# A change to a kernel

A Trainium2 kernel in Tile. Each change is traced through the code before it is run; then its result is given, and at the end why.

## The inputs

From the reference program:

~~~python
D_MODEL = 1024
BATCH = 1
SEQ = 512
DEPTH = 2
GRID_W = 64
CTX_LEN = 256
EPS = 1e-6
N_Q_HEADS = 8
N_KV_HEADS = 2
HEAD_DIM = 64
Q_PER_KV = N_Q_HEADS // N_KV_HEADS
ATTN_WIDTH = N_Q_HEADS * HEAD_DIM
KV_WIDTH = N_KV_HEADS * HEAD_DIM
Q_BLOCK = 128
ROPE_THETA = 10000.0
POOL_WINDOWS = (2, 4, 8, 16)
POOL_GROUP = 128
POOL_WIDTH = POOL_GROUP * len(POOL_WINDOWS)
SG_GROUPS = 4
SG_GROUP_WIDTH = 128
SG_CHUNK = 128
SG_WIDTH = SG_GROUPS * SG_GROUP_WIDTH
CONV_WIDTH = 512
CONV_K = 3
EVEN_IN = ATTN_WIDTH + 2 * KV_WIDTH + POOL_WIDTH
ODD_IN = 2 * SG_WIDTH + 3 * CONV_WIDTH
MIX_WIDTH = ATTN_WIDTH + POOL_WIDTH
N_GROUPS = 4
EXPERTS_PER_GROUP = 4
N_EXPERTS = N_GROUPS * EXPERTS_PER_GROUP
TOP_K = 2
D_EXPERT = 256
kernel_name = 'hybrid_diffusion_attn_pool_sgmlp_conv_hmoe'
~~~

The reference program's inputs, by name, type and shape:

~~~text
x: float32 [1, 512, 1024]
c: float32 [1, 1024]
ctx: float32 [1, 256, 1024]
c_ctx: float32 [1024]
mod_w: float32 [2, 1024, 6144]
mod_b: float32 [2, 6144]
norm1_g: float32 [2, 1024]
norm2_g: float32 [2, 1024]
even_w_in: float32 [1, 1024, 1280]
q_gain: float32 [1, 64]
k_gain: float32 [1, 64]
pool_w: float32 [1, 4, 128, 128]
pool_scale: float32 [1, 512]
even_w_out: float32 [1, 1024, 1024]
odd_w_in: float32 [1, 1024, 2560]
sg_gain: float32 [1, 4, 128]
sg_w: float32 [1, 4, 128, 128]
sg_b: float32 [1, 4, 128]
conv_w: float32 [1, 3, 1, 512]
odd_w_out: float32 [1, 1024, 1024]
router_g_w: float32 [2, 1024, 4]
router_g_b: float32 [2, 4]
router_e_w: float32 [2, 1024, 16]
router_e_b: float32 [2, 16]
w_gate: float32 [2, 16, 1024, 256]
w_up: float32 [2, 16, 1024, 256]
w_down: float32 [2, 16, 256, 1024]
~~~

## The kernel

This version passes the check below. Parts that the changes do not touch are left out, as marked.

~~~python
from contextlib import ExitStack
import numpy as np
import concourse.bass as bass
import concourse.bacc as bacc
import concourse.tile as tile
from concourse import mybir
from concourse.bass_utils import run_bass_kernel_spmd
F32 = mybir.dt.float32
F32R = mybir.dt.float32r
BF16 = mybir.dt.bfloat16
I32 = mybir.dt.int32
AF = mybir.ActivationFunctionType
# ... lines 13 to 15 left out
ENG = mybir.EngineType
D = 1024
SEQ = 512
CTX = 256
NT = SEQ // 128
KT = D // 128
# ... lines 22 to 25 left out
NE = 16
DE = 256
# ... lines 28 to 31 left out
HALF = D // 2
ORD = [4 * (u % 4) + u // 4 for u in range(NE)]
# ... lines 34 to 46 left out
def shape_constants():
# ... lines 48 to 58 left out
    rows = (pos // 64).astype(np.float32)[:, None] * inv
    cols = (pos % 64).astype(np.float32)[:, None] * inv
    rc = np.concatenate([np.cos(rows), np.cos(rows), np.cos(cols), np.cos(cols)], 1).astype(np.float32)
    rs = np.concatenate([-np.sin(rows), np.sin(rows), -np.sin(cols), np.sin(cols)], 1).astype(np.float32)
# ... lines 63 to 104 left out
def lay_out(i):
# ... lines 106 to 134 left out
    gu = np.stack([f["w_gate"], f["w_up"]], 3)
    gu = gu.reshape(2, NE, 2, 4, 128, 2, 2, DE // 2).transpose(0, 1, 2, 4, 3, 6, 5, 7)
    out["wgu"] = np.ascontiguousarray(gu).reshape(2 * NE * 2 * 128, 4 * 2 * DE)
# ... lines 138 to 141 left out
WE, WR, WS = (32, 20), (0, 0, 20), (12, 24)
# ... lines 143 to 151 left out
AH, G2, G3 = 3, 2, 4
PL = SEQ + 16
class Builder:
# ... lines 155 to 171 left out
    def pool(self, es, name, bufs=1, **kw):
        return es.enter_context(self.tc.tile_pool(name=name, bufs=bufs, reuse_waits="tile", **kw))
# ... lines 174 to 185 left out
    def layer(self, l):
        with ExitStack() as mx:
# ... lines 188 to 191 left out
            with es:
                self.raw2 = self.pool(es, f"raw2_{l}", bufs=RAW2, side="right")
                self.R = self.pool(es, f"rt{l}", side="right")
# ... lines 195 to 201 left out
    def fill(self, n=1):
        while n > 0 and self.fillers:
            try:
                next(self.fillers[0])
                n -= 1
            except StopIteration:
                self.fillers.pop(0)
# ... lines 209 to 217 left out
    def raw_any(self, src):
# ... lines 219 to 233 left out
        if GATE <= self.nraw <= RAW1 + RAW2 + RAW3 + 2:
            self.tc.add_manual_dep(self.last_load, self.gather[1].name,
# ... lines 236 to 238 left out
    def split(self, src):
# ... lines 240 to 242 left out
        self.last_hi = nc.scalar.copy(hi, src).ins
        nc.vector.tensor_tensor(lo, src, hi.bitcast(F32), op=ALU.subtract)
        return hi, lo
    def split_to(self, hi, lo, src):
        nc = self.nc
        nc.scalar.copy(hi, src)
# ... lines 249 to 282 left out
    def setup(self):
# ... lines 284 to 301 left out
        self.s1 = [k.tile([128, KT, 2], F32, name=f"s1_{l}") for l in range(2)]
        self.sh1 = [k.tile([128, KT, 2], F32, name=f"sh1_{l}") for l in range(2)]
        self.recI = k.tile([128, NT, 2], BF16, name="recI")
        for t in range(NT):
            nc.gpsimd.memset(self.recI[:, t, 0:1], 256.0 * t - OOB)
# ... lines 307 to 310 left out
        self.gather = {}
# ... lines 312 to 314 left out
    def table(self, func):
        t = self.sm.tile([128, 1], F32, name="tbl", bufs=1)
        self.nc.scalar.activation(t, self.ident[:, 0:1], func)
    def warm(self, n, after=None, sync=False, out=None):
        kind = mybir.DependencyClass.Sync if sync else mybir.DependencyClass.NoSync
        for _ in range(n):
            m = self.nc.tensor.matmul(self.ada if out is None else out, self.ones_b, self.ones_b[:, None, :].to_broadcast([128, 4, 128]),
                                      start=True, stop=True).ins
            if after is not None:
                self.tc.add_manual_dep(m, after.name, mybir.DependencyInfo(kind, mybir.DependencyReason.DATA),
                                       reason="clock")
                after = None
# ... lines 327 to 340 left out
    def front_end(self, l, fq):
# ... lines 342 to 344 left out
        nc.scalar.copy(row, self.ada[:, :256])
# ... lines 346 to 351 left out
        for m in range(M):
            nc.vector.tensor_tensor(self.s1[l][:, fs, m], cp[:, :, 1, m], col("bsc"), op=ALU.add)
            nc.vector.scalar_tensor_tensor(self.s1[l][:, fs, m], self.s1[l][:, fs, m], 1.0, col("n1"),
                                           op0=ALU.add, op1=ALU.mult)
            nc.vector.tensor_tensor(self.sh1[l][:, fs, m], cp[:, :, 0, m], col("bsh"), op=ALU.add)
    def ahead(self, loads, n=2):
# ... lines 358 to 363 left out
    def adaln_front(self, l):
        loads = [lambda n=n: self.raw(self.i["modw"][l, 0, n]) for n in range(8)]
        for n, w in self.ahead(loads):
# ... lines 367 to 370 left out
    def adaln_back(self, l):
# ... lines 372 to 374 left out
        for n, w in self.ahead(loads):
# ... lines 376 to 387 left out
    def router_parts(self, l, row, j0):
# ... lines 389 to 394 left out
        if j0 == 0:
            nc.vector.tensor_tensor(rw, rw, cp[:, :, :, None].to_broadcast([128, 2, 4, 20]), op=ALU.mult)
# ... lines 397 to 400 left out
        for kt in range(KT):
            nc.tensor.matmul(ps, col[:, kt // 4, kt % 4:kt % 4 + 1].to_broadcast([128, 128]), rw[:, kt // 4, kt % 4],
                             start=(kt == 0), stop=(kt == KT - 1))
        nc.vector.tensor_tensor(self.cb[l], ps, self.V("rb", 20 * l, 20 * l + 20), op=ALU.add)
    def adaln_back_dve(self, l):
        nc = self.nc
        scv = self.sc.rearrange("p (k m) -> p k m", m=2)
        steps = [(G, hf, kp) for G in (1, 2) for hf in range(2) for kp in range(4)]
        def load(G, hf, kp):
            src = self.i["modw"][l, G, 2 * kp:2 * kp + 2, :, hf * 1024:(hf + 1) * 1024]
            return self.raw(src.rearrange("k p n -> p k n")).rearrange("p (k n) -> p k n", k=2)
        def finish(G, hf, acc):
            for j in range(2):
                r = 32 * (2 * hf + j)
                nc.tensor.matmul(self.ada[r:r + 1], self.C("iota", 1, 2), acc[:, j * 512:(j + 1) * 512],
                                 start=True, stop=True, tile_position=(0, r))
            if hf == 0:
                nc.gpsimd.dma_start(self.modb.rearrange("(j r) n -> j r n", r=32)[:, 0], self.i["modb"][l, G - 1])
            if hf:
# ... lines 420 to 425 left out
        for n, w in self.ahead([lambda a=a: load(*a) for a in steps], AHD):
            G, hf, kp = steps[n]
            if kp == 0:
                acc = self.ad.tile([128, 1024], F32, name="acc", bufs=2)
            for k in range(2):
                s = scv[:, 2 * kp + k, 0:1]
                if kp == k == 0:
                    nc.scalar.activation(acc, w[:, k], AF.Copy, scale=s)
                else:
                    nc.vector.scalar_tensor_tensor(acc, w[:, k], s, acc, op0=ALU.mult, op1=ALU.add)
            if kp == 3:
                late.append((n + LAG, (G, hf, acc)))
            if late and late[0][0] <= n:
                finish(*late.pop(0)[1])
            yield
        for _ in range(LAG):
            yield
        while late:
            finish(*late.pop(0)[1])
# ... lines 445 to 455 left out
    def bcasts(self, eng=None):
        for nm in ("g1", "s2", "sh2"):
            self.bcast(nm, self.bcp, eng)
    def bcast(self, nm, pool, eng=None):
        t = pool.tile([128, D], F32, name="bc_" + nm)
        G, j = {"g1": (0, 0), "sh2": (0, 2), "s2": (1, 0)}[nm]
        src = self.rowd[self.l, G:G + 1, j:j + 2].rearrange("a j n -> a (j n)")
        (eng or self.nc.gpsimd).dma_start(t, src.to_broadcast([128, D]))
# ... lines 464 to 473 left out
    def normed(self, srcs, pool):
        ss = [self.row_ss(s, pool) for s in srcs]
        rs = [self.sm.tile([128, 1], F32, name="rstd", bufs=4) for _ in srcs]
# ... lines 477 to 479 left out
        for _ in range(4):
            link(next(steps[0]))
        for t in range(len(srcs)):
            for _ in range(4):
                link(next(steps[t]))
                if t + 1 < len(srcs):
                    link(next(steps[t + 1]))
# ... lines 487 to 490 left out
    def mod_T(self, xns, l, m, hi, lo, kt, ps, tmp, act=False, after=None):
# ... lines 492 to 495 left out
        s, b = self.s1[l][:, kt, m:m + 1], self.sh1[l][:, kt, m:m + 1]
        a = nc.scalar.activation(hi[:, kt, :], ps, AF.Identity, bias=b, scale=s).ins
# ... lines 498 to 500 left out
        if act:
            nc.scalar.activation(full, ps, AF.Identity, bias=b, scale=s)
# ... lines 503 to 518 left out
    def dense_tok(self, raws, aT, pp, toks=range(NT)):
# ... lines 520 to 529 left out
    def dense_feat(self, raws, aT, pp):
        outs = [pp.tile([128, 512], F32, name="acc", bufs=self.nacc) for _ in range(4)]
# ... lines 532 to 542 left out
    def rope_tables(self, T, n):
        a = T.tile([128, NT, HD], F32, name=f"ra_{n}")
        b = T.tile([128, NT, HD], F32, name=f"rb_{n}")
        for d, c, g in ((a, "rc", n + "g"), (b, "rs", n + "gs")):
            self.nc.gpsimd.tensor_tensor(d, self.C(c).rearrange("p (t d) -> p t d", t=NT),
                                         self.V(g)[:, None, :].to_broadcast([128, NT, HD]), op=ALU.mult)
        return a, b
    def even_mixer(self):
        nc, tc, i = self.nc, self.tc, self.i
        with ExitStack() as es:
# ... lines 553 to 558 left out
            with ExitStack() as e1:
# ... lines 560 to 565 left out
                qs = [pp.tile([128, 512], F32, name="acc", bufs=4) for _ in range(NT)]
                with ExitStack() as e2:
# ... lines 568 to 570 left out
                    with ExitStack() as e3:
# ... lines 572 to 580 left out
                        with tc.issue_after(self.last_sq):
                            nc.scalar.dma_start(self.cst, i["cst"][:, C_FIRST:])
                            self.table(AF.Exp)
                        nc.gpsimd.tensor_copy(self.tri_b, self.C("tri"))
                        nc.gpsimd.tensor_scalar(self.recI[:, :, 1], self.C("pcol").to_broadcast([128, NT]), 2.0, None, op0=ALU.mult)
# ... lines 586 to 598 left out
                        self.warm(WS[0], self.x_load[1], True, qs[3])
# ... lines 600 to 602 left out
                        self.warm(WS[1], None, True, qs[3])
                        for f in range(4):
# ... lines 605 to 611 left out
                            else:
                                rk = self.rope_kv(kv, NT, 2, kT, vst, pp, K)
                                next(rk)
                            for k4, h, l in self.chunk(wq[f // 2], f % 2, 4):
                                kt = 4 * (f // 2) + k4
# ... lines 617 to 619 left out
                    for t in range(NT):
                        nc.scalar.copy(qsb[:, t], qs[t])
# ... lines 622 to 625 left out
                    ps = [pp.tile([128, 512], F32, name="acc", bufs=4) for _ in range(4)]
                    def pproj(c, c2):
                        for k4, h, l in self.chunk(wp[c], c2, 4):
                            kt = 4 * c + k4
# ... lines 630 to 642 left out
                    for t in range(2):
                        r = self.row_rstd(cx[:, t], Q, "rp_s", 2)
                        nc.scalar.activation(cx[:, t], cx[:, t], AF.Copy, scale=r)
# ... lines 646 to 657 left out
                    next(rc)
                    rq = self.rope_q(qsb, qtab, qT, pp, Q)
                    next(rq)
                    pproj(1, 0)
                    self.fill(2)
                    next(rk, None)
                    rc.send((None, Q))
                    next(rc, None)
                    for _ in range(4):
                        next(rq)
                    pproj(1, 1)
                    self.fill(2)
                    for _ in rq:
                        pass
                    pT = []
                    for g in range(4):
# ... lines 674 to 677 left out
                        nc.scalar.copy(pt[:, o + 8:o + 8 + SEQ], ps[g])
# ... lines 679 to 683 left out
    def rms_rope(self, xn, nt, nh, tab, T):
        nc = self.nc
        bh = lambda v: v[:, :, None, :].to_broadcast([128, nt, nh, v.shape[-1]])
# ... lines 687 to 695 left out
    def rope_q(self, qsb, tab, qT, pp, T):
# ... lines 697 to 705 left out
        for t in range(NT):
            x = qsb[:, t].rearrange("p (o h d) -> p o h d", o=1, h=NH)
            nc.vector.tensor_tensor(x, x, r[:, None, t * NH:(t + 1) * NH, None].to_broadcast([128, 1, NH, HD]), op=ALU.mult)
# ... lines 709 to 715 left out
            for g in range(2):
# ... lines 717 to 720 left out
                nc.vector.tensor_copy(q, ps) if g else nc.scalar.copy(q, ps)
            yield
    def rope_kv(self, kv, nt, kc0, kT, vst, pp, K):
# ... lines 724 to 732 left out
        nc.vector.tensor_tensor(xn, k, r.rearrange("p (t h) -> p t h", h=2)[:, :, :, None].to_broadcast([128, nt, 2, HD]), op=ALU.mult)
        self.split_to(vst[:, kc0:kc0 + nt, :, 0:HD], vst[:, kc0:kc0 + nt, :, HD:], v)
        tab, T = yield
        if tab is None:
            nc.gpsimd.tensor_tensor(xn, xn, self.V("kg")[:, None, None, :].to_broadcast([128, nt, 2, HD]), op=ALU.mult)
# ... lines 738 to 742 left out
        for t0 in range(0, nt, 2):
            st = self.wsp.tile([128, 1024], F32R, name="wl").rearrange("p (t h q a d) -> p t h q a d", t=2, h=2, q=2, a=2)
            xt = x[:, t0:t0 + 2]
            for dd in range(2):
                nc.scalar.copy(st[:, :, :, 0, dd], xt)
                nc.vector.tensor_tensor(st[:, :, :, 1, dd], xt, st[:, :, :, 0, dd].bitcast(F32), op=ALU.subtract)
            for t in range(2):
# ... lines 750 to 754 left out
                nc.scalar.copy(kT[:, :, :, kc * 128:(kc + 1) * 128], ps)
    def attn(self, qT, kT, vst, pT):
        nc = self.nc
        with ExitStack() as e1:
            pp = self.opp = self.pool(self.mx, "at_ps", space=PSUM)
            S = self.pool(e1, "at_s", bufs=2)
            st = {}
            def scores(h, t):
                sp = pp.tile([128, 1024], F32, name="sp", bufs=2)
                kv = h // 4
                for a, b in ((0, 512), (512, NKEY)):
                    for p in range(2):
                        nc.tensor.matmul(sp[:, a:b], qT[:, h, t * 128:(t + 1) * 128], kT[:, kv, p, a:b],
                                         start=(p == 0), stop=(p == 1))
                mx = self.sm.tile([128, 1], F32, name="mx", bufs=4)
                st["last"] = nc.vector.tensor_reduce(mx, sp[:, :NKEY], axis=AX.X, op=ALU.max).ins
                nb = self.sm.tile([128, 1], F32, name="nb", bufs=4)
                nc.vector.tensor_scalar(nb, mx, -0.125, None, op0=ALU.mult)
                pe = S.tile([128, NKEY], F32, name="pe")
                if t % 2 == 0:
                    st["sm", h, t // 2] = self.sm.tile([128, 2], F32, name="psum", bufs=4)
                nc.scalar.activation(pe, sp[:, :NKEY], AF.Exp, bias=nb, scale=0.125,
                                     accum_out=st["sm", h, t // 2][:, t % 2:t % 2 + 1])
                st["pe", h, t] = pe
            def transp(h, t):
                pe = st.pop(("pe", h, t))
                if t % 2 == 0:
                    st["p", h, t // 2] = tuple(S.tile([128, NKC, 256], F32R, name=n) for n in ("ph", "pl"))
# ... lines 783 to 791 left out
            def values(h, tt):
                kv = h // 4
                ph, pl = st.pop(("p", h, tt))
# ... lines 795 to 798 left out
                os = S.tile([128, 256], F32, name="os")
                nc.scalar.copy(os, po[:, :256])
                ri = self.sm.tile([128, 2], F32, name="ri", bufs=4)
                nc.vector.reciprocal(ri, st.pop(("sm", h, tt)))
# ... lines 803 to 805 left out
                if h % 2 == 0:
                    st["otm"] = S.tile([128, 2, 2, HD], F32, name="otm")
                otm = st["otm"]
                nc.vector.tensor_tensor(otm[:, :, h % 2], ov, ri[:, :, None].to_broadcast([128, 2, HD]), op=ALU.mult)
# ... lines 810 to 817 left out
            for j in range(n + 3):
# ... lines 819 to 831 left out
                if j in (19, 22, 25, 28):
                    self.pooling((j - 19) // 3, pT, poolw, pp, st["last"])
        self.fill_all()
    def pooling(self, g, pT, poolw, pp, after):
# ... lines 836 to 845 left out
        with self.tc.issue_after(after):
# ... lines 847 to 858 left out
        nc.scalar.activation(self.mixpool[:, 0, g], ps, AF.Copy, scale=s)
        nc.vector.scalar_tensor_tensor(self.mixpool[:, 1, g], ps, s, self.mixpool[:, 0, g].bitcast(F32),
                                       op0=ALU.mult, op1=ALU.subtract)
    def odd_mixer(self):
        nc, tc, i = self.nc, self.tc, self.i
        with ExitStack() as e1:
# ... lines 865 to 876 left out
            if WE[0]:
                self.warm(WE[0])
                self.warm(WE[1], self.h_load, True)
# ... lines 880 to 886 left out
            with tc.issue_after(self.last_sq):
                self.table(AF.Exp)
            sgw = T.tile([128, 512], F32, name="sgw")
            sgbt = T.tile([128, 512], F32, name="sgb")
            with tc.issue_after(self.last_sq):
# ... lines 892 to 902 left out
            for t in range(NT):
                v = T.tile([128, 4, 128], F32, name="vn", bufs=NT)
                nc.vector.tensor_tensor(v, vs[t].rearrange("p (g c) -> p g c", g=4),
                                        r[:, 4 * t:4 * t + 4, None].to_broadcast([128, 4, 128]), op=ALU.mult)
# ... lines 907 to 910 left out
            for g in range(4):
# ... lines 912 to 914 left out
                nc.vector.scalar_tensor_tensor(sT[:, g].rearrange("p (n c) -> p n c", n=4), ps, self.V("sgg", g, g + 1),
                                               sgb[:, g, None, :].to_broadcast([128, 4, 128]), op0=ALU.mult, op1=ALU.add)
# ... lines 917 to 919 left out
            for g in range(4):
                nc.scalar.copy(z[:, g, 1:1 + SEQ], hs[g])
# ... lines 922 to 926 left out
            for g in range(4):
                zc = T.tile([128, SEQ], F32, name="zc", bufs=2)
                nc.scalar.activation(zc, z[:, g, 0:SEQ], AF.Copy, scale=cw[:, 0, g:g + 1])
# ... lines 930 to 940 left out
    def op_acc(self):
        t = self.opp.tile([128, 1024], F32, name="sp", bufs=2)
        return [t[:, 0:512], t[:, 512:1024]]
    def op_load(self, wname, half):
        ws = {c: self.raw(self.i[wname][half, c]) for c in (1, 0)}
        return [lambda c=c, c2=c2: [(4 * c + k, h, lo) for k, h, lo in self.chunk(ws[c], c2, 4)] for c, c2 in self.ORDER]
# ... lines 947 to 956 left out
    def out_proj(self, wname, l):
        nc, tc = self.nc, self.tc
        R = self.R
        self.td = self.dr.tile([2 * SEQ, HALF], F32, name=f"td{l}")
        self.acc = self.out.rearrange("s (h d) -> (s h) d", h=2) if l == 1 else self.dr.tile([2 * SEQ, HALF], F32, name="hd")
# ... lines 962 to 966 left out
        g2 = self.bc["g2"] = R.tile([128, HALF], F32, name="bc_g2")
        for j in range(2):
            (nc.scalar if G2Q else nc.gpsimd).dma_start(g2[64 * j:64 * j + 64], self.rowd[l, 1, 2 + j:3 + j].to_broadcast([64, HALF]))
# ... lines 970 to 973 left out
        with ExitStack() as es:
            S = self.pool(es, f"op{l}")
# ... lines 976 to 980 left out
            def logits(src, half, dst):
                ps = pp.tile([128, 512], F32, name="tp", bufs=2).rearrange("p (k n) -> p k n", k=4)
                for k4 in range(4):
                    nc.tensor.transpose(ps[:, k4], src[:, k4 * 128:(k4 + 1) * 128], self.ident)
                tT = S.tile([128, 4, 128], F32, name="tT", bufs=2)
                nc.scalar.copy(tT, ps)
                def products():
                    for k4 in range(4):
                        kt = 4 * half + k4
                        m = nc.tensor.matmul(dst, tT[:, k4], rw[:, kt], start=False, stop=(kt == KT - 1),
# ... lines 991 to 993 left out
            def scaled(t, half):
                cs = slice(half * 512, (half + 1) * 512)
                if not half:
                    us[t] = S.tile([128, D], F32, name="u", bufs=3)
                return nc.vector.tensor_tensor(us[t][:, cs], self.h[:, t, cs], self.bc["s2"][:, cs], op=ALU.mult).ins
            def update(y, t, half):
                cs = slice(half * 512, (half + 1) * 512)
                z = S.tile([128, 512], F32, name="yo", bufs=2)
                nc.vector.tensor_tensor(z, y, self.bc["g1"][:, cs], op=ALU.mult)
                (nc.gpsimd if half == 0 else nc.vector).tensor_tensor(self.h[:, t, cs], self.h[:, t, cs], z, op=ALU.add)
                last = scaled(t, half) if half or t < 2 else None
                junk = S.tile([128, 512], BF16, name="junk")
                nc.scalar.activation(junk, self.h[:, t, cs], AF.Square, accum_out=ssq[:, half, t:t + 1])
                if half:
                    nc.scalar.dma_start(accv[t], self.h[:, t])
                return last
# ... lines 1010 to 1024 left out
            def store(t, r, cut=0, q=None):
# ... lines 1026 to 1028 left out
                if cut < D:
                    nc.scalar.activation(u[:, cut:], u[:, cut:], AF.Copy, scale=r)
# ... lines 1031 to 1038 left out
            for t in range(2):
                update(y0[t], t, 0)
            ya = self.op_acc()
            for n in range(4):
                chs.append(w1[n]())
                proj(ya, chs[n], (0, 1), 4, 3)
                if n < 2:
                    update(y0[2 + n], 2 + n, 0)
                if parts:
                    parts.pop(0)()
                parts.append(tr(n, 0))
            for t in (0, 1):
                update(ya[t], t, 1)
            yb = [None, None] + self.op_acc()
            late = []
            for n in (3, 2, 1, 0):
# ... lines 1055 to 1059 left out
                if n == 3:
                    parts.pop(0)()
                    parts += [tr(0, 1), tr(1, 1)]
                    ra = rstd(0)
                if n == 2:
                    parts.pop(0)()
                    parts.pop(0)()
# ... lines 1067 to 1071 left out
            for t in (2, 3):
                for ch in late:
                    proj(yb, ch, (t,), 2, 5)
                if t == 2:
                    last = update(yb[t], t, 1)
                else:
                    with tc.issue_after(last):
                        update(yb[t], t, 1)
                m = tr(t, 1)()
                rb[t], last_rs = rstd1(t)
                if t == 2:
                    with tc.issue_after(last):
                        scaled(3, 0)
                store(t, rb[t], CUT[t - 2], nc.scalar if t - 2 in SQ else None)
            self.warm(WR[0], m)
            with tc.issue_after(last_rs):
                for t in (2, 3):
                    lgs(t, rb[t])
    def moe(self, l):
        nc = self.nc
        with ExitStack() as es:
            R = self.R = self.pool(es, f"mt{l}")
            self.raw3 = self.pool(es, f"raw3_{l}", bufs=RAW3) if RAW3 else None
            self.nraw = 0
            self.gbuf = [R.tile([128, 2, HALF], F32, name=f"gath{j}") for j in range(GB)]
# ... lines 1097 to 1104 stand in the diff
                accv = self.acc.rearrange("(t p h) d -> t p (h d)", p=128, h=2)
                for t in range(NT):
                    ld = nc.sync.dma_start(self.h[:, t], accv[t]).ins
                    self.behind_adds(ld)
                    if not t:
                        self.h_load = ld
    def route(self, R, pp):
        nc = self.nc
        v = nc.vector
        T3 = lambda nm: R.tile([128, NT, 4], F32, name=nm)
        T2 = lambda nm: R.tile([128, NT], F32, name=nm)
        T4 = lambda nm, dt=F32: R.tile([128, NT, 4, 4], dt, name=nm)
        f = lambda z: z.rearrange("p t g e -> p t (g e)")
# ... lines 1118 to 1124 stand in the diff
            n = 4 - d
            last = 5 * (n - 1) + 1
            v.tensor_tensor(bt[:, :, d:d + last:5], e[:, :, d:4], e[:, :, 0:n], op=ALU.is_gt)
            v.tensor_tensor(bt[:, :, 4 * d:4 * d + last:5], e[:, :, 0:n], e[:, :, d:4], op=ALU.is_ge)
        rk = R.tile([128, NT, 5, 4], F32, name="rk")
        v.tensor_reduce(rk.rearrange("p t g e -> p (t g) e"), bt.rearrange("p a (i j) -> p a i j", j=4), axis=AX.X, op=ALU.add)
        ohg = T3("ohg")
        v.tensor_scalar(ohg, rk[:, :, 0], 0.0, None, op0=ALU.is_equal)
        re = rk[:, :, 1:5]
        gb = ohg[:, :, :, None].to_broadcast([128, NT, 4, 4])
        Ab, E1, E2 = T4("Ab", BF16), T4("E1"), T4("E2")
        v.scalar_tensor_tensor(Ab, re, 1.5, gb, op0=ALU.is_lt, op1=ALU.mult)
        A = f(Ab)
        pos = pp.tile([128, 512], F32, name="hp")[:, :(NT + 1) * NE].rearrange("p (t e) -> p t e", e=NE)
        for t in range(NT + 1):
            for s in range(t):
# ... lines 1141 to 1143 left out
        pa = R.tile([128, NT, NE], F32, name="pa")
        v.tensor_tensor(pa, pos[:, 0:NT], A, op=ALU.mult)
        cnt = R.tile([128, NE], F32, name="cnt")
        v.tensor_copy(cnt, pos[:, NT])
        self.warm(WR[1], m.ins)
        yield pa, rec, cnt
# ... lines 1150 to 1159 left out
        v.tensor_tensor(eg, g, gmx[:, :, None].to_broadcast([128, NT, 4]), op=ALU.subtract)
# ... lines 1161 to 1176 left out
        v.tensor_copy(rec[:, :, :, 2], tE(f(Wt)))
        v.tensor_tensor(wr, tE(f(Wt)), rec[:, :, :, 2], op=ALU.subtract)
        v.tensor_copy(rec[:, :, :, 3], wr)
        v.tensor_tensor(wq, wr, rec[:, :, :, 3], op=ALU.subtract)
        v.tensor_copy(rec[:, :, :, 4], wq)
        yield
    def route_extra(self, R, tb):
        nc, v = self.nc, self.nc.vector
        cnt = tb["cnt"]
# ... lines 1186 to 1188 left out
        for th in (256.0, 384.0):
            v.tensor_scalar(tmp, cnt, th, None, op0=ALU.is_gt)
# ... lines 1191 to 1200 left out
        xid = self.C("xid")[:, :, None].to_broadcast([128, NX, NE])
        v.tensor_tensor(selx, cb[:, None, 0:NE].to_broadcast([128, NX, NE]), xid, op=ALU.is_le)
        v.tensor_tensor(selt, cb[:, None, 1:NE + 1].to_broadcast([128, NX, NE]), xid, op=ALU.is_gt)
        v.tensor_tensor(selx, selx, selt, op=ALU.mult)
        off = R.tile([128, NX, NE], F32, name="off")
        v.tensor_tensor(off, xid, cb[:, None, 0:NE].to_broadcast([128, NX, NE]), op=ALU.subtract)
        v.tensor_scalar(off, off, -128.0, -128.0, op0=ALU.mult, op1=ALU.add)
        xe = R.tile([128, NX], F32, name="xe")
        v.tensor_tensor(selt, selx, self.C("iota", 0, NE)[:, None, :].to_broadcast([128, NX, NE]), op=ALU.mult)
# ... lines 1210 to 1212 left out
        tb.update(selx=selx, off=off, xe=xe, nx=nx)
    def onehot(self, pos, b, pool):
        oh = pool.tile([128, NT, 2, 64], BF16, name="oh", bufs=4)
        io = self.C("iota", 1 + 64 * b, 65 + 64 * b)
        self.nc.vector.tensor_tensor(oh, io[:, None, None, :].to_broadcast([128, NT, 2, 64]),
                                     pos[:, :, None, None].to_broadcast([128, NT, 2, 64]), op=ALU.is_equal)
        return oh.rearrange("p t h s -> p t (h s)")
    def slots(self, oh, rec, ps, ids=True):
        n = ps.shape[-1]
        if ids:
            self.nc.tensor.matmul(ps, self.tri_b, self.oob[:, :n], start=True, stop=False)
        for t in range(NT):
            m = self.nc.tensor.matmul(ps, oh[:, t], rec[:, t], start=(t == 0 and not ids), stop=(t == NT - 1))
        return m.ins
    def decode_idx(self, ps, n, R, tag):
        idx = R.tile([128, n], I32, name="idx" + tag)
        with self.nc.allow_low_precision(reason="integers"):
            return idx, self.nc.vector.tensor_reduce(idx, ps[:, :, 0:2], axis=AX.X, op=ALU.add).ins
    def decode_w(self, ps, n, R, tag):
        w = R.tile([128, n], F32, name="w" + tag)
        self.nc.vector.tensor_reduce(w, ps, axis=AX.X, op=ALU.add)
        return w
    def experts(self, l, es):
        nc, tc = self.nc, self.tc
        R = self.R
        S = self.pool(es, f"mo{l}", bufs=2)
        pp = self.pool(es, f"mop{l}", space=PSUM)
        rt = self.route(R, pp)
        pa, rec, cnt = next(rt)
# ... lines 1242 to 1285 stand in the diff
            le = l * NE + ORD[u]
            ws = [self.raw_any(gui[(le * 2 + c) * 128:(le * 2 + c + 1) * 128]) for c in range(2)]
            ws.append(self.raw_any(dni[le * 128:(le + 1) * 128]))
            return ws
        def counts():
            c = R.tile([1, NE], I32, name="cnti")
            nc.vector.tensor_copy(c.rearrange("p (a b) -> p a b", a=4), cnt[0:1].rearrange("p (b a) -> p a b", a=4))
            regs = []
            for u in range(0, NE, 4):
                _, r = nc.values_load_multi_w_load_instructions(
                    c[0:1, u:u + 4], engines=[ENG.PE, ENG.Activation, ENG.DVE], min_val=0, max_val=SEQ,
                    skip_runtime_bounds_check_because="numbers of tokens")
                regs += r
            return regs
# ... lines 1300 to 1365 stand in the diff
    def rows(self, u, k, idx):
        self.gather[u] = self.nc.gpsimd.indirect_dma_start(out=self.gbuf[u % len(self.gbuf)][:, k], out_offset=None,
                                                           in_=self.td,
                                                           in_offset=bass.IndirectOffsetOnAxis(ap=idx, axis=0),
                                                           bounds_check=2 * SEQ - 1, oob_is_err=False).ins
    def unit_t(self, u, k, S, pp):
        nc = self.nc
        g = self.gbuf[u % len(self.gbuf)]
        tp = pp.tile([128, 4, 128], F32, name="tp", bufs=2)
        for c in range(4):
            nc.tensor.transpose(tp[:, c], g[:, k, c * 128:(c + 1) * 128], self.ident)
        tf = S.tile([128, 4, 128], F32, name="tf", bufs=3)
        nc.scalar.copy(tf[:, 0:2], tp[:, 0:2])
        nc.vector.tensor_copy(tf[:, 2:4], tp[:, 2:4])
# ... lines 1380 to 1398 stand in the diff
        nc.scalar.copy(hf, hp)
        return hf
    def down(self, hf, u, k, w, ws, pp):
        nc = self.nc
        yp = pp.tile([128, HALF], F32, name="yp", bufs=2)
        for j in range(2):
            for c in range(2):
                nc.tensor.matmul(yp[64 * c:64 * c + 64], hf[:, 64 * j:64 * j + 64],
                                 ws[2][:, j * 1024 + c * 512:j * 1024 + c * 512 + 512],
                                 start=(j == 0), stop=(j == 1), tile_position=(0, 64 * c), skip_group_check=True)
        nc.vector.scalar_tensor_tensor(self.ys[u % len(self.ys)][:, k], yp, w, self.bc["g2"], op0=ALU.mult, op1=ALU.mult)
    def add_rows(self, u, k, idx, after=None):
        tc = self.tc
        s = self.nc.gpsimd.indirect_dma_start(out=self.acc, out_offset=bass.IndirectOffsetOnAxis(ap=idx, axis=0),
                                              in_=self.ys[u % len(self.ys)][:, k], in_offset=None,
                                              bounds_check=2 * SEQ - 1, oob_is_err=False, compute_op=ALU.add).ins
        if after is not None:
            tc.add_manual_dep(s, after.name, mybir.DependencyInfo(mybir.DependencyClass.NoSync, mybir.DependencyReason.DATA),
                              reason="gathers first")
        if u < NE:
            g = u % 4
            for (v, kk), o in self.added.items():
                if v == u or v % 4 != g:
                    tc.declare_no_dep(s, o.name, reason="other rows")
                else:
                    self.wait_for(s, o)
        else:
            self.behind_adds(s)
        self.added[u, k] = s
    def wait_for(self, ins, before):
        self.tc.add_manual_dep(ins, before.name,
                               mybir.DependencyInfo(mybir.DependencyClass.Sync, mybir.DependencyReason.DATA),
                               reason="the same rows")
# ... lines 1432 to 1434 left out
    def extra_tables(self, l, x, tb, S, pp, tag):
        nc, v = self.nc, self.nc.vector
        R = self.R
        px = R.tile([128, NT, NE], F32, name="px")
        v.tensor_tensor(px, tb["pa"], tb["off"][:, x, None, :].to_broadcast([128, NT, NE]), op=ALU.add)
        v.tensor_tensor(px, px, tb["selx"][:, x, None, :].to_broadcast([128, NT, NE]), op=ALU.mult)
        pos = R.tile([128, NT], F32, name="posx")
        v.tensor_reduce(pos, px, axis=AX.X, op=ALU.add)
        rx = R.tile([128, NT, 3, NE], F32, name="rx")
        v.tensor_tensor(rx, tb["rec"][:, :, :, 2:5].rearrange("p e t c -> p t c e"),
                        tb["selx"][:, x, None, None, :].to_broadcast([128, NT, 3, NE]), op=ALU.mult)
        rr = R.tile([128, NT, 3], F32, name="rr")
        v.tensor_reduce(rr, rx, axis=AX.X, op=ALU.add)
        rb = R.tile([128, NT, 5], BF16, name="rrb")
        v.tensor_copy(rb[:, :, 2:5], rr)
        v.tensor_copy(rb[:, :, 0:2], self.recI)
        sp = pp.tile([128, 512], F32, name="hp")[:, :10].rearrange("p (e c) -> p e c", c=5)
        for k in range(2):
            self.slots(self.onehot(pos, k, S), rb, sp[:, k])
        idx, _ = self.decode_idx(sp, 2, R, "x" + tag)
        w = self.decode_w(sp[:, :, 2:5], 2, R, "x" + tag)
        wi = R.tile([128, 3], F32, name="wif")
        pc = self.C("pcol")
        for c in range(3):
            m, o = (256.0, l * NE * 256 + c * 128) if c < 2 else (128.0, l * NE * 128)
            v.scalar_tensor_tensor(wi[:, c:c + 1], tb["xe"][:, x:x + 1], m, pc, op0=ALU.mult, op1=ALU.add)
            v.tensor_scalar(wi[:, c:c + 1], wi[:, c:c + 1], float(o), None, op0=ALU.add)
        wii = R.tile([128, 3], I32, name="wii" + tag)
        v.tensor_copy(wii, wi)
        def load():
            ws = []
            for c in range(3):
                t = self.raw2.tile([128, 2048], F32, name="raw")
                src = self.i["wgu"] if c < 2 else self.i["wdn"]
                nc.gpsimd.indirect_dma_start(out=t, out_offset=None, in_=src,
                                             in_offset=bass.IndirectOffsetOnAxis(ap=wii[:, c:c + 1], axis=0),
                                             bounds_check=src.shape[0] - 1, oob_is_err=False)
                ws.append(t)
            return ws
        return [idx[:, k:k + 1] for k in range(2)], [w[:, k:k + 1] for k in range(2)], load
    def extras(self, l, tb, S, pp, x0):
        nc, tc = self.nc, self.tc
        _, regs = nc.values_load_multi_w_load_instructions(
            tb["nx"][0:1, 0:1], engines=list(mybir.ALL_ENGINES), min_val=0, max_val=NX,
            skip_runtime_bounds_check_because="the number of further blocks")
        with ExitStack() as es:
            for x in range(x0, NX):
                es.enter_context(tc.If(regs[0] > x))
                ids, w, load = self.extra_tables(l, x, tb, S, pp, "d")
                ws = load()
                for k in range(2):
                    self.rows(NE + x, k, ids[k])
                    gu = self.gu_new(pp)
# ... lines 1488 to 1494 stand in the diff
def kernel(**inputs):
    arrays = lay_out(inputs)
    nc = bacc.Bacc("TRN2", target_bir_lowering=False, num_devices=1)
    ins = {n: nc.dram_tensor(n, arrays[n].shape, mybir.dt.from_np(arrays[n].dtype), kind="ExternalInput").ap()
           for n in NAMES}
    out = nc.dram_tensor("out", (SEQ, D), F32, kind="ExternalOutput").ap()
    with tile.TileContext(nc) as tc:
        Builder(tc, ins, out).build()
    r = run_bass_kernel_spmd(nc, [{n: arrays[n] for n in NAMES}], core_ids=[0])
    return r.results[0]["out"].reshape(1, SEQ, D)
~~~

## The check

Each version is built for the chip and then run in the instruction-level simulator with its race detector on. The run must end, and the outputs must be finite and agree with the reference within bounds. A version can fail by a data race, a semaphore race, a deadlock, NaN or inf, wrong values, a read of memory that it has not written, or a refusal by the build. The simulator fills memory that was never written with NaN and refuses most reads of bytes that still belong to an earlier tile. Tile gives a tile its slot at its first write; tiles of one tag take their slots in the order in which the code first writes them, while other ready work may be reordered; a deadlock over slots is found when the kernel is built.

## Change 1, to the kernel above

~~~diff
--- before.py
+++ after.py
@@ -1097,8 +1097,6 @@
             for g in self.gbuf:
                 nc.scalar.activation(g.rearrange("p b d -> p (b d)"), self.h[:, 0], AF.Copy, scale=0.0)
             self.ys = [R.tile([128, 2, HALF], F32, name=f"ys{j}") for j in range(YS)]
-            for y in self.ys:
-                nc.gpsimd.memset(y, 0.0)
             self.added = {}
             self.experts(l, es)
             if l == 0:
@@ -1118,7 +1116,7 @@
         bE = lambda ap: ap[:, :, None].to_broadcast([128, NT, NE])
         tE = lambda z: z.rearrange("p t e -> p e t")
         rec = R.tile([128, NE, NT, 5], BF16, name="rec")
-        nc.gpsimd.tensor_copy(rec[:, :, :, 0:2], self.recI[:, None].to_broadcast([128, NE, NT, 2]))
+        nc.scalar.copy(rec[:, :, :, 0:2], self.recI[:, None].to_broadcast([128, NE, NT, 2]))
         bt = self.bt
         e = self.lg.rearrange("p t (g e) -> p (t g) e", e=4)
         for d in range(1, 4):
@@ -1242,44 +1240,46 @@
         tb = dict(pa=pa, rec=rec, cnt=cnt)
         gui, dni = self.i["wgu"], self.i["wdn"]
         ids, ws_, th, ws, gu, nrows = {}, {}, {}, {}, {}, {}
-        def table(n):
-            return pp.tile([128, 512], F32, name="hp")[:, :n * 10].rearrange("p (e c) -> p e c", c=5)
-        def group(a, b):
-            sp = table(b - a)
-            for u in range(a, b):
-                for k in range(2):
-                    self.slots(self.onehot(pa[:, :, ORD[u]], k, S), rec[:, ORD[u]], sp[:, 2 * (u - a) + k])
-            n = 2 * (b - a)
-            idx, _ = self.decode_idx(sp, n, R, str(a))
-            w = self.decode_w(sp[:, :, 2:5], n, R, str(a))
-            for u in range(a, b):
-                for k in range(2):
-                    j = 2 * (u - a) + k
-                    ids[u, k], ws_[u, k] = idx[:, j:j + 1], w[:, j:j + 1]
+        def table():
+            return pp.tile([128, 512], F32, name="hp")[:, :20].rearrange("p (e c) -> p e c", c=5)
+        pairs = [(u, k) for u in range(2) for k in range(2)]
+        ohs = {}
+        def onehots(a):
+            for u, k in pairs:
+                ohs[a + u, k] = self.onehot(pa[:, :, ORD[a + u]], k, S)
+        def group(a):
+            sp = table()
+            for u, k in pairs:
+                self.slots(ohs.pop((a + u, k)), rec[:, ORD[a + u]], sp[:, 2 * u + k])
+            idx, _ = self.decode_idx(sp, 4, R, str(a))
+            w = self.decode_w(sp[:, :, 2:5], 4, R, str(a))
+            for u, k in pairs:
+                j = 2 * u + k
+                ids[a + u, k], ws_[a + u, k] = idx[:, j:j + 1], w[:, j:j + 1]
         def first_group():
-            sp = table(2)
-            ohs = {}
-            for k in range(2):
-                for u in range(2):
+            sp = table()
+            order = [(0, 0), (1, 0), (0, 1), (1, 1)]
+            for n in range(5):
+                if n < 4:
+                    u, k = order[n]
+                    ohs[u, k] = self.onehot(pa[:, :, ORD[u]], k, S)
+                if n:
+                    u, k = order[n - 1]
                     j = 2 * u + k
-                    ohs[u, k] = oh = self.onehot(pa[:, :, ORD[u]], k, S)
-                    m = self.slots(oh, rec[:, ORD[u], :, 0:2], sp[:, j, 0:2])
+                    m = self.slots(ohs[u, k], rec[:, ORD[u], :, 0:2], sp[:, j, 0:2])
                     ids[u, k], last = self.decode_idx(sp[:, j:j + 1], 1, R, f"f{j}")
                     self.rows(u, k, ids[u, k])
-                    if k == 0 and u:
-                        self.warm(WR[2], m)
-                        th.update({(n, 0): self.unit_t(n, 0, S, pp) for n in range(2)})
-            with tc.issue_after(last):
-                next(rt)
+            self.warm(WR[2], m)
+            next(rt)
             for u in range(2):
-                for k in range(2):
-                    j = 2 * u + k
-                    self.slots(ohs[u, k], rec[:, ORD[u], :, 2:5], sp[:, j, 2:5], False)
+                th[u, 0] = self.unit_t(u, 0, S, pp)
+            return sp, last
+        def first_weights(sp):
+            for u, k in pairs:
+                self.slots(ohs.pop((u, k)), rec[:, ORD[u], :, 2:5], sp[:, 2 * u + k, 2:5], False)
             w = self.decode_w(sp[:, :, 2:5], 4, R, "f")
-            for u in range(2):
-                for k in range(2):
-                    ws_[u, k] = w[:, 2 * u + k:2 * u + k + 1]
-            return last
+            for u, k in pairs:
+                ws_[u, k] = w[:, 2 * u + k:2 * u + k + 1]
         def load(u):
             if u >= NE:
                 return xload[u - NE]()
@@ -1300,66 +1300,72 @@
         nst = STRAIGHT[l]
         n = NE + nst
         xload = {}
-        last = first_group()
-        ahead = 2
-        ws[0] = load(0)
-        with tc.issue_after(last):
+        with tc.manual_schedule(engines={ENG.PE, ENG.Activation, ENG.DVE}):
+            sp, last = first_group()
+            ahead = 2
+            ws[0] = load(0)
             gu[0] = self.gu_new(pp)
-            self.gu_half(gu[0], th[0, 0], ws[0], 0)
-            self.gu_half(gu[0], th.pop((0, 0)), ws[0], 1)
-        for u in range(n):
-            if u + 1 < n:
-                ws[u + 1] = load(u + 1)
-            if u == 0:
-                with tc.issue_after(last):
-                    regs = counts()
-                group(2, 6)
-            if u == G2:
-                group(6, 10)
-            if u == G3:
-                group(10, 16)
-            if u == 5:
-                with tc.issue_after(last):
+            for c in range(2):
+                self.gu_half(gu[0], th[0, 0], ws[0], c)
+            th.pop((0, 0))
+            first_weights(sp)
+            onehots(2)
+            regs = counts()
+            for u in range(n):
+                if u + 1 < n:
+                    ws[u + 1] = load(u + 1)
+                sg = self.gated(gu[u], S)
+                if u % 2 == 0 and u + 2 < NE:
+                    group(u + 2)
+                if u == 6:
+                    for x in range(nst):
+                        (ids[NE + x, 0], ids[NE + x, 1]), (ws_[NE + x, 0], ws_[NE + x, 1]), xload[x] = self.extra_tables(l, x, tb, S, pp, str(x))
+                while ahead < min(n, u + AH + 1) and (ahead, 0) in ids:
+                    for k in range(2):
+                        self.rows(ahead, k, ids[ahead, k])
+                    ahead += 1
+                if u + 2 < n:
+                    th[u + 2, 0] = self.unit_t(u + 2, 0, S, pp)
+                more = u + 1 < n
+                if more:
+                    gu[u + 1] = self.gu_new(pp)
+                    self.gu_half(gu[u + 1], th[u + 1, 0], ws[u + 1], 0, 0, 2)
+                hf = self.hidden(sg, S, pp)
+                if more:
+                    self.gu_half(gu[u + 1], th[u + 1, 0], ws[u + 1], 0, 2, 4)
+                gu.pop(u)
+                def one():
+                    self.down(hf, u, 0, ws_[u, 0], ws[u], pp)
+                def rest(a, b):
+                    if more:
+                        self.gu_half(gu[u + 1], th[u + 1, 0], ws[u + 1], 1, a, b)
+                def both():
+                    t1 = self.unit_t(u, 1, S, pp)
+                    one()
+                    g1 = self.gu_new(pp)
+                    for c in range(2):
+                        self.gu_half(g1, t1, ws[u], c)
+                    s1 = self.gated(g1, S)
+                    rest(0, 2)
+                    h1 = self.hidden(s1, S, pp)
+                    rest(2, 4)
+                    self.down(h1, u, 1, ws_[u, 1], ws[u], pp)
+                if u < NE:
+                    with tc.If(regs[u] > 64) as cmp:
+                        both()
+                    with cmp.Else():
+                        one()
+                        rest(0, 4)
+                else:
+                    both()
+                th.pop((u + 1, 0), None)
+                ws.pop(u)
+                for k in range(2):
+                    self.add_rows(u, k, ids[u, k], self.gather[ahead - 1])
+                if u % 2 == 0 and u + 4 < NE:
+                    onehots(u + 4)
+                if u == 4:
                     self.route_extra(R, tb)
-            if u == 6:
-                for x in range(nst):
-                    (ids[NE + x, 0], ids[NE + x, 1]), (ws_[NE + x, 0], ws_[NE + x, 1]), xload[x] = self.extra_tables(l, x, tb, S, pp, str(x))
-            while ahead < min(n, u + AH + 1):
-                for k in range(2):
-                    self.rows(ahead, k, ids[ahead, k])
-                ahead += 1
-            if u + 2 < n:
-                th[u + 2, 0] = self.unit_t(u + 2, 0, S, pp)
-            if u + 1 < n:
-                gu[u + 1] = self.gu_new(pp)
-                self.gu_half(gu[u + 1], th[u + 1, 0], ws[u + 1], 0)
-            hf = self.hidden(gu.pop(u), S, pp)
-            def rest():
-                if u + 1 < n:
-                    self.gu_half(gu[u + 1], th[u + 1, 0], ws[u + 1], 1)
-            def one():
-                self.down(hf, u, 0, ws_[u, 0], ws[u], pp)
-            def both():
-                t1 = self.unit_t(u, 1, S, pp)
-                one()
-                g1 = self.gu_new(pp)
-                self.gu_half(g1, t1, ws[u], 0)
-                self.gu_half(g1, t1, ws[u], 1)
-                rest()
-                h1 = self.hidden(g1, S, pp)
-                self.down(h1, u, 1, ws_[u, 1], ws[u], pp)
-            if u < NE:
-                with tc.If(regs[u] > 64) as cmp:
-                    both()
-                with cmp.Else():
-                    one()
-                    rest()
-            else:
-                both()
-            th.pop((u + 1, 0), None)
-            ws.pop(u)
-            for k in range(2):
-                self.add_rows(u, k, ids[u, k], self.gather[ahead - 1])
         if l == 0:
             self.pre = [self.raws("wodd", g) for g in (1, 2)]
         self.extras(l, tb, S, pp, nst)
@@ -1380,19 +1386,22 @@
         return tf
     def gu_new(self, pp):
         return pp.tile([128, DE], F32, name="gu", bufs=2)
-    def gu_half(self, gu, tf, ws, c):
-        for k4 in range(4):
+    def gu_half(self, gu, tf, ws, c, a=0, b=4):
+        for k4 in range(a, b):
             for j in range(2):
                 self.nc.tensor.matmul(gu[64 * j:64 * j + 64], tf[:, k4, 64 * c:64 * c + 64],
                                       ws[c][:, k4 * 512 + j * 256:k4 * 512 + j * 256 + 256],
                                       start=(c == k4 == 0), stop=(c == 1 and k4 == 3), tile_position=(0, 64 * j),
                                       skip_group_check=True)
-    def hidden(self, gu, S, pp):
+    def gated(self, gu, S):
         nc = self.nc
         sg = S.tile([128, 128], F32, name="sg")
         nc.scalar.activation(sg, gu[:, 0:128], AF.Silu)
         hm = S.tile([128, 128], F32, name="hm")
         nc.vector.tensor_tensor(hm, gu[:, 128:256], sg, op=ALU.mult)
+        return hm
+    def hidden(self, hm, S, pp):
+        nc = self.nc
         hp = pp.tile([128, 512], F32, name="hp")[:, :128]
         nc.tensor.transpose(hp, hm, self.ident)
         hf = S.tile([128, 128], F32, name="hf")
@@ -1488,7 +1497,7 @@
                     tf = self.unit_t(NE + x, k, S, pp)
                     for c in range(2):
                         self.gu_half(gu, tf, ws, c)
-                    self.down(self.hidden(gu, S, pp), NE + x, k, w[k], ws, pp)
+                    self.down(self.hidden(self.gated(gu, S), S, pp), NE + x, k, w[k], ws, pp)
                     self.add_rows(NE + x, k, ids[k])
 NAMES = ["x", "ctx", "cst", "vec", "modw", "modb", "n2", "wq", "wkv", "wp", "woe", "wodd", "woo",
          "poolw", "sgw", "sgb", "rw", "wgu", "wdn"]
~~~

### Trace

1. The diff, hunk by hunk.
- H1 (`moe`): removes `nc.gpsimd.memset(y, 0.0)` on every `ys{j}` tile, [128, 2, 512] fp32.
- H2 (`route`): the copy `recI` → `rec[:, :, :, 0:2]` (bf16, SBUF) moves from GpSimd to ScalarE.
- H3 (`experts`, helpers): `table()` is fixed at 20 columns of PSUM tag "hp". `onehots(a)` makes four "oh" tiles (bufs=4) ahead of `group(a)`, which now covers two units. `first_group` lags the slots one step behind the onehots. The weight columns move to `first_weights`. `unit_t` for units 0 and 1 moves after `next(rt)`.
- H4 (main loop): wrapped in `tc.manual_schedule` for PE, ACT and DVE. `gated` comes first, then `group(u+2)` on even u. Gathers are guarded by `(ahead, 0) in ids`. `gu_half` is cut into k4 ranges. `onehots(u+4)` and `route_extra` (u == 4) sit at the end of the trip.
- H5: `gu_half` takes a, b; `hidden` is split into `gated` and `hidden`. Tags "gu" (bufs=2), "sg", "hm", "hf", "hp".
- H6 (`extras`): calls `hidden(gated(...))`.

2. H1: who writes `ys` once the memset is gone? The only printed writer is in `down`: `scalar_tensor_tensor(self.ys[u % len(self.ys)][:, k], yp, w, ...)`. The reader is `add_rows`: `in_=self.ys[u % len(self.ys)][:, k]`. The loop calls `add_rows(u, k, ...)` under `for k in range(2)`, outside the `If`, for every unit.
Inside the `If`, `both()` runs `down` for k=0 and k=1. The `Else` runs `one()`, which writes k=0 only. On the Else path `ys[u % YS][:, 1]` is therefore not written for unit u, and it holds whatever an earlier unit u−YS, u−2·YS, ... wrote.
For u < YS there is no earlier unit. The value of YS is in lines left out.

3. Is the Else path taken? The condition is `regs[u] > 64`, with regs the token count of expert `ORD[u]`. There are 512 tokens × TOP_K 2 = 1024 assignments over 16 experts, a mean of exactly 64. Unless all sixteen counts equal 64, some lie below; if all equal 64, none passes `> 64`. So at least one unit per layer takes Else.
The scatter reads unwritten bytes when the first unit on a given `ys` buffer (u = 0..YS−1) takes Else. With a mean on the threshold, each such unit has about an even chance or better. Over two layers, each with its own pool `mt{l}`, it is very likely that this happens at least once. In layer 0 those bytes were never written or belong to an earlier pool's tile (attention or out-projection).

4. Does the index mask stop the read? In `slots`, `matmul(ps, self.tri_b, self.oob[:, :n], start=True)` seeds the table, and `recI` carries `256.0 * t - OOB`. A filled slot cancels the offset and an empty slot keeps OOB. With a count ≤ 64, block k=1 (iota 65..128) matches no position, so all 128 indices exceed `bounds_check=2 * SEQ - 1`. With `oob_is_err=False` nothing should land in `acc`, and NaN does not reach the output this way.
The source operand is still the plain pattern `ys[..][:, 1]` with `in_offset=None`, all 128 partitions × 2 KiB. The Trainium skill does not say whether a skipped scatter row leaves its source unread. The instruction as printed names those bytes as input, and no line has written them under the name `ys{j}`. The removed memset was the only write that covered this path. Finding: a read of unwritten or foreign memory.

5. H2: ScalarE reads and writes SBUF in bf16. The output is [16, 4, 2] with a step of 5 elements and element-aligned starts; the input broadcasts over NE with three free dims. A bf16 value passes through fp32 unchanged. `recI` is written in setup and in `even_mixer`, long before. Columns 2:5 come from DVE in `next(rt)` and are disjoint. The operands are legal.

6. Tag "oh", four slots. `first_group` writes (0,0), (1,0), (0,1), (1,1). Their last readers are the matmuls in `first_weights`, which precede `onehots(2)` in the code, so the DVE writes wait on PE work that needs nothing later from DVE.
`group(2)` at u=0 frees all four and `onehots(4)` follows at the end of u=0. This continues to u=10 → `onehots(14)` and u=12 → `group(14)`. At u=12, 16 < 16 fails, so no further onehots are made.
At u=6, `extra_tables` takes "oh" after `group(8)` and before `onehots(10)`, when all four slots are free. The keys popped match the keys set.

7. Tag "hp", one slot. The order is `pos`, first table, table(2), hp(0), and so on. `pos` is last read by `pa` and `cnt` before the first yield. The first table lives until `decode_w` in `first_weights`, and `unit_t` uses "tp" and `gu_half` uses "gu" in between. Whether the left-out second part of `route` takes an "hp" tile cannot be seen; it sat inside the table's life before the change as well, at `next(rt)`.
For the written-bits: each id group has `start=True`, which clears the bank's bits but not its data, as the Trainium skill, page "PSUM — Partial Sum Buffer", states. The groups run one after another on PE, each in its own columns. The weight groups start with `start=(t == 0 and not ids)`. Each group is complete before the next start, so no open sum is overwritten.

8. Tag "gu", two slots. At u=0, gu[0] is last read by `gated`. gu[1] takes the other slot. `g1` in `both()` takes gu[0]'s slot, which was released before the `If`. At u=1, `gated(gu[1])` frees its slot and gu[2] finds one free.
The accumulation for gu[u+1] is c=0 k4 0–1, then 2–3, then c=1 through `rest(0,2)` and `rest(2,4)`, or `rest(0,4)`. All eight steps occur on both paths. `start` is only at c = k4 = 0, with j=0 and j=1 on partitions 0–63 and 64–127, which are separate quadrants. The matmuls in between go to other tiles and so to other banks.
"hm" and "hf" (bufs=2) hold at most the k=0 and k=1 tiles. The k=0 `hm` is consumed by `hidden` before the `If`.

9. Gathers, with AH=3. At u=0, ids up to 3 exist and the limit is 4, so rows 2 and 3 are gathered; `unit_t(2)` has its rows. At u=1, unit 4 has no ids yet and `unit_t(3)` has its rows. At u=2, `group(4)` gives rows 4 and 5. At u=12, rows 14 and 15 follow. At u=13 the extra unit 16 is gathered if nst > 0.
The lead never exceeds u+3, the old bound, so a `gbuf` slot is reused no sooner than before. `gather[ahead - 1]` always exists. `route_extra` at u=4 precedes `extra_tables` at u=6. `ws_[0, k]` is set by `first_weights` before the first `down`.

10. `manual_schedule`: its definition is not printed, so nothing is concluded from it. Taken as code order on PE, ACT and DVE, every slot wait in steps 6–8 points at an earlier instruction, so no cycle forms. `counts()` precedes the first `If`. H6 keeps the same data flow as before.

11. Weighing. Slots, accumulation groups and indices close. The open fault is that of steps 2–4: `add_rows(u, 1)` reads `ys[u % YS][:, 1]` after an Else branch that never wrote it. It is met at the first of units 0..YS−1 with a count ≤ 64. The out-of-range indices keep NaN out of `acc`, so the expected failure is the refused read and not a bad output. A pass needs either skipped rows to go unread or every first unit to exceed 64 tokens. The forecast is a read of unwritten or foreign memory.

Verdict before the run: it reads memory that it has not written, or goes out of bounds (chance of passing: 36 in 100).

### Result

The version read memory that it had not written, or went out of bounds.

~~~text
RuntimeError: Attempt to read data for sbuf tensor ys2_3139 (id: 470) accessed memory that's potentially conflicting with
  - mixpool_1257 (line 199, 
~~~

## Trying a fix

Steps 2 to 4 found this fault: the message, cut after line 199, names `ys2_3139` (id 470) as read over bytes of `mixpool_1257`. Each `ys{j}` needs a write before any scatter; the removed memset alone supplies it on both branches, so those two lines return.

~~~diff
--- before.py
+++ after.py
@@ -1098,4 +1098,6 @@
                 nc.scalar.activation(g.rearrange("p b d -> p (b d)"), self.h[:, 0], AF.Copy, scale=0.0)
             self.ys = [R.tile([128, 2, HALF], F32, name=f"ys{j}") for j in range(YS)]
+            for y in self.ys:
+                nc.gpsimd.memset(y, 0.0)
             self.added = {}
             self.experts(l, es)
~~~

The memset writes both halves of every `ys{j}` before `self.experts(l, es)`, so an Else branch leaves defined zeros for `add_rows(u, 1)`, and the first write waits for the earlier tile's last use. No tile is added, so the space total stays. The remaining risk is a second fault hidden behind this one, in the reordered main loop or its manual schedule; steps 6 to 9 found none, so a pass is likely. Chance of passing: 84 in 100.

The patched version passed the check.

The run confirms that the missing fill was the fault (the patched version was not run on a chip). The patch cures it but undoes H1 whole. `[:, 0]` needed no fill: `down` writes it on both branches before `add_rows`. The forecast's "leaves defined zeros" holds only until `both()` fills that half; later Else units find that older product. Hidden faults are excluded only as far as the check goes.

## Why change 1 failed

The deciding rule comes from the check: most reads of bytes that still belong to an earlier tile are refused. The message and the passing run together indicate that it holds for a scatter's source even where the indices are meant to exceed `bounds_check`. Before the change, the GpSimd fill gave those bytes a writer ahead of the unit loop. Whether a chip would be harmed by such rows was not run.

The trace in hindsight. Steps 2 to 4 decided it, and they hold.

The result settles step 4's doubt for the simulator: the source counts as read although the rows are to be skipped. It also shows that `YS` is at least 3, and that the bytes were foreign, as step 3 allowed.

Step 3's chance per unit was a guess. Step 4 rested on the unprinted `OOB` and `self.oob`, step 7 on the left-out part of `route`, and step 10 on the unprinted `manual_schedule`. The patched version differs from the failing one only by the two restored lines, so nothing that steps 5 to 10 cover failed the check; a pass does not prove each of their claims. The trace named no second fault.

To carry over. When a change removes an initial fill of a tile, list every reader of that tile and check that on each branch of an `If`/`Else` the part read afterwards has been written, in the branch or earlier. In this simulator an indirect scatter's source counts as read even where its indices are out of range, so source bytes that still belong to an earlier tile are refused.
